# A change to a kernel

A Trainium2 kernel in raw Bass. Each change is traced through the code before it is run; then its result is given, and at the end why.

## The inputs

From the reference program:

~~~python
D_MODEL = 1024
BATCH = 1
SEQ = 1024
DEPTH = 2
HEAD_DIM = 64
ROPE_THETA = 10000.0
RMS_EPS = 1e-6
MIX_HALF = D_MODEL // 2
A_HEADS = MIX_HALF // HEAD_DIM
A_KV_HEADS = 2
IDX_HEADS = 8
IDX_DIM = 64
DSA_TOPK = 256
Q_BLOCK = 128
B_HEAD_DIM = 128
B_HEADS = MIX_HALF // B_HEAD_DIM
B_CHUNK = 64
C_WIDTH = MIX_HALF
C_BLOCKS = 8
C_BLOCK_W = C_WIDTH // C_BLOCKS
CONV_WIDTH = 4
RG_C = 8.0
D_HEADS = MIX_HALF // HEAD_DIM
D_KV_HEADS = 2
WINDOW = 128
MLP_HIDDEN = 4 * D_MODEL
N_EVEN = (DEPTH + 1) // 2
N_ODD = DEPTH // 2
EVEN_SPLITS = (A_HEADS * HEAD_DIM, A_KV_HEADS * HEAD_DIM, A_KV_HEADS * HEAD_DIM,
               IDX_HEADS * IDX_DIM, IDX_DIM, IDX_HEADS,
               MIX_HALF, MIX_HALF, MIX_HALF, MIX_HALF)
ODD_SPLITS = (C_WIDTH, C_WIDTH, D_HEADS * HEAD_DIM, D_KV_HEADS * HEAD_DIM, D_KV_HEADS * HEAD_DIM)
kernel_name = 'hybrid_dsa_hgrn2_rglru_swa_trunk'
~~~

The reference program's inputs, by name, type and shape:

~~~text
x: float32 [1, 1024, 1024]
positions: int32 [1, 1024]
norm_mix_g: float32 [2, 1024]
norm_mlp_g: float32 [2, 1024]
even_w_in: float32 [1, 1024, 3400]
even_w_out: float32 [1, 1024, 1024]
a_q_norm_g: float32 [1, 64]
a_k_norm_g: float32 [1, 64]
b_lb_logits: float32 [2, 512]
b_out_norm_g: float32 [1, 128]
odd_w_in: float32 [1, 1024, 1792]
odd_w_out: float32 [1, 1024, 1024]
c_conv_w: float32 [1, 4, 512]
c_conv_b: float32 [1, 512]
c_rgate_w: float32 [1, 8, 64, 64]
c_rgate_b: float32 [1, 512]
c_igate_w: float32 [1, 8, 64, 64]
c_igate_b: float32 [1, 512]
c_lambda: float32 [1, 512]
d_q_norm_g: float32 [1, 64]
d_k_norm_g: float32 [1, 64]
d_sinks: float32 [1, 8]
mlp_w_up: float32 [2, 1024, 4096]
mlp_w_down: float32 [2, 4096, 1024]
~~~

## The kernel

This version passes the check below. Parts that the changes do not touch are left out, as marked.

~~~python
from contextlib import ExitStack
import math
import numpy as np
import concourse.bass as bass
from concourse import mybir
ALU = mybir.AluOpType
ACT = mybir.ActivationFunctionType
AX_X = mybir.AxisListType.X
F32 = mybir.dt.float32
F32R = mybir.dt.float32r
BF16 = mybir.dt.bfloat16
F16 = mybir.dt.float16
# ... lines 13 to 16 left out
P = 128
S = 1024
D = 1024
T = S // P
KC = D // P
HT = S // 2
HID = 4 * D
HD = 64
NH = 8
TOPK = 256
EPS = 1e-6
# ... lines 28 to 33 stand in the diff
C_G, C_X, D_Q, D_K, D_V = 0, 512, 1024, 1536, 1664
R_GMIX, R_GMLP, R_CONVB, R_RB, R_IB, R_LAM, R_CONVW, R_LB, R_GB, R_AQ, R_AK, R_DQ, R_DK = (
# ... lines 36 to 47 left out
    def link(self, instruction):
        self.wait(self.mark(instruction))
def build(nc, a, inv_freq, out):
    with ExitStack() as ctx:
        base = (nc.sbuf_base + 31) // 32 * 32
        KB = 1024
        def at(name, off, shape, dt=F32):
            return nc.alloc_sbuf_tensor_at(name, shape, dt, offset=base + off)
        def sem(name):
            return ctx.enter_context(nc.semaphore(name))
        R_H, R_WH, R_WL, R_RAW, R_X, R_U, R_C = 0, 64 * KB, 96 * KB, 128 * KB, 136 * KB, 168 * KB, 200 * KB
        M1, M2 = R_WH + 16 * KB, R_WL + 16 * KB
        h_hi = at("h_hi", R_H, [P, KC, S], F32R)
        h_lo = at("h_lo", R_H + 32 * KB, [P, KC, S], F32R)
        w_hi = at("w_hi", R_WH, [P, 8, 1024], F32R)
        w_lo = at("w_lo", R_WL, [P, 8, 1024], F32R)
        w_raw = at("w_raw", R_RAW, [P, 2, 1024])
# ... lines 65 to 70 stand in the diff
            co[0] += (cols * size + 31) // 32 * 32
            return t
# ... lines 73 to 93 left out
        SCOFF = [0, 128]
# ... lines 95 to 175 left out
        ub = at("ub", R_C, [P, 2, HT])
        ps = ctx.enter_context(nc.psum_tensor("ps", [P, 8, 512], F32))
# ... lines 178 to 199 left out
        MIX1 += [("dk", 0, cols(w1, D_K)), ("dv", 0, cols(w1, D_V))]
# ... lines 201 to 218 stand in the diff
                    return m
            return None
        def by_heads(n):
            return U_OUT0 <= n < U_OUT0 + 4 or U_OUT1 + 4 <= n < U_OUT1 + 8
        def dmas_of(n):
            if by_heads(n):
                return 2
            if n < U_OUT0:
                return len(MIX0[n][2])
# ... lines 228 to 237 stand in the diff
        (const_landed, cs_saved, cs_landed, consts_built, tables_arg, tables_ready, ct_turned, ct_ready, small_arg,
         small_exp, n_sd, n_xn, n_turned, n_hi, n_lo, proj_done, proj_free, down_done, x_added, u_hi_ready, u_squared, u_ready,
# ... lines 240 to 242 left out
         oc_hi, oc_lo, out_saved) = (sem(n) for n in (
# ... lines 244 to 249 left out
        ik_hi, ik_lo, iq_hi, iq_lo = (sem(n) for n in ("ik_hi", "ik_lo", "iq_hi", "iq_lo"))
        iq_moved = [sem("iq_moved0"), sem("iq_moved1")]
# ... lines 252 to 280 left out
        H_MLP0 = 2 * len(MIX0)
# ... lines 282 to 288 stand in the diff
        def rope_index(layer, kind, j, hf):
            return ROPE0.index((kind, j, hf)) if layer == 0 else len(ROPE0) + ROPE1.index((kind, j, hf))
        def sq_index(layer, kind, j, hf):
            order = [r for r in (ROPE0, ROPE1)[layer] if r[0] in ("aq", "ak", "dq", "dk")]
            return 10 * layer + order.index((kind, j, hf))
        def unit_used(n):
            if n < U_OUT0:
                return proj_done, 2 * n + 2
# ... lines 297 to 311 stand in the diff
            i = (p - SC_FIRST) * SC_PER
# ... lines 313 to 333 left out
        MAX_BANKS = [(0, 1, 4, 7), (0, 1)]
# ... lines 335 to 361 left out
        def block_outputs(layer, q):
            return slice(None), slice(4 * layer, 4 * layer + 4), query_cols(q)
        @block.sync
        def _(sp):
            def load_unit(n, pieces):
                if n >= 2:
# ... lines 368 to 374 stand in the diff
                if t == 0:
                    sp.dma_start(gain0[:], a["norm_mix_g"][0:1, :].to_broadcast((P, D))).then_inc(gain_landed, 16)
            for n in range(2):
                load_unit(n, MIX0[n][2])
            def rows_of(r, ap):
                sp.dma_start(crow[r:r + ap.shape[0], 0:ap.shape[1]], ap).then_inc(const_landed, 16)
# ... lines 381 to 393 left out
            for n, (_, _, pieces) in enumerate(MIX0):
                if n >= 2:
                    load_unit(n, pieces)
                if n == 3:
                    sp.wait_ge(tables_ready, 2)
                    sp.dma_start(scr_cs[:, 0, :], cosT[:]).then_inc(cs_saved, 16)
                    sp.dma_start(scr_cs[:, 1, :], sinT[:]).then_inc(cs_saved, 16)
            def load_out(first, w, before_fifth):
                for j in range(N_OUT):
                    n = first + j
                    if j == 4:
                        sp.wait_ge(*before_fifth)
                    if not by_heads(n):
                        load_unit(n, [(None, w[0, j * P:(j + 1) * P, :])])
                        continue
                    sp.wait_ge(w_ready, n - 1)
                    for g in range(2):
                        r = j // 4 * 512 + g * 4 * HD + j % 4 * HD
# ... lines 412 to 428 stand in the diff
                load_unit(U_MIX1 + n, pieces)
                if n == 1:
                    sp.wait_ge(gw_zero, 1)
                    for i, w in enumerate(("c_rgate_w", "c_igate_w")):
                        blocks = a[w][0].rearrange("(n two) c d -> two c n d", two=2)
                        for par in range(2):
                            rows_ = slice(par * HD, par * HD + HD)
                            sp.dma_start(gw[rows_, 4 * i:4 * i + 4, rows_], blocks[par]).then_inc(gw_landed, 16)
# ... lines 437 to 443 stand in the diff
        def _(pool):
            own = Count(pool, own_pool)
            g = nc.gpsimd
            ones = onec[:].to_broadcast((P, 1024))
            def window_and_causal_masks():
                own.link(g.memset(cbias[:], 0.0))
                own.link(g.affine_select(out=cbias[:, 0:P], in_=cbias[:, 0:P], compare_op=ALU.is_gt, fill=-BIG,
                                         base=0, pattern=[[1, P]], channel_multiplier=-1))
                return g.affine_select(out=cbias[:, P:2 * P], in_=cbias[:, P:2 * P], compare_op=ALU.is_ge,
# ... lines 453 to 461 stand in the diff
                g.tensor_tensor(w_hi[:, k, :], w_raw[:, n % 2, :], ones, ALU.mult).then_inc(w_hi_ready, 1)
            def split_low(n):
                k = slot_of(n)
                pool.wait_ge(w_hi_ready, n + 1)
                g.tensor_tensor(w_lo[:, k, :], w_raw[:, n % 2, :], w_hi[:, k, :].bitcast(F32),
                                ALU.subtract).then_inc(w_ready, 1)
# ... lines 468 to 486 stand in the diff
                                     pattern=[[-1, P]], channel_multiplier=1))
            for h in range(2):
                own.link(g.memset(head_ones[h * HD:(h + 1) * HD, h * HD:(h + 1) * HD], 1.0))
            for c, k0, v in ((0, 32, -1.0), (32, 0, 1.0), (64, 96, -1.0), (96, 64, 1.0)):
                own.link(g.affine_select(out=rot[:, c:c + 32], in_=rot[:, c:c + 32], compare_op=ALU.not_equal,
# ... lines 492 to 517 left out
            def attention(layer, PF, PH, PL, diag):
# ... lines 519 to 530 left out
                for n in range(STEPS[layer]):
# ... lines 532 to 540 left out
                    if u is not None and u % 2:
                        q = u // 2
                        dst = block_outputs(layer, q)
# ... lines 544 to 558 left out
            for n in range(7 * T):
# ... lines 560 to 575 left out
                if l == L_SPLIT:
# ... lines 577 to 582 left out
                    else:
# ... lines 584 to 590 stand in the diff
                    pool.wait_ge(n_turned, 48)
# ... lines 592 to 595 left out
            pool.wait_ge(att["pv_done"], len(TILES[0]) + len(TILES[1]))
# ... lines 597 to 607 stand in the diff
        @block.scalar
        def _(act):
            own = Count(act, own_act)
            s = nc.scalar
            def norm(phase):
                def high(t):
                    for b in range(2):
                        act.wait_ge(n_turned, phase * 16 + 2 * t + b + 1)
# ... lines 616 to 644 left out
            def rope_part(layer, kind, j, hf, p):
# ... lines 646 to 649 left out
                src = ps[:, p % 4, :]
# ... lines 651 to 672 left out
            def attention(layer, Q, QS, K, KS, V, VH, PF, PH):
# ... lines 674 to 718 left out
                for n in range(STEPS[layer]):
# ... lines 720 to 732 left out
                    if u is not None:
# ... lines 734 to 738 left out
                        s.activation(oz[half(g), q % 2, :], ps[half(1 - g), 5 + g, :], ACT.Copy).then_inc(att["o_copied"], 1)
                    q = block_begun(layer, n)
                    if q is not None:
                        if layer == 0 and q + 3 < T:
                            signs(q + 3)
                        if q >= 1 and q + NQ - 1 < T:
                            query_high(q + NQ - 1)
# ... lines 746 to 763 stand in the diff
                    act.wait_ge(sc_done, max(n for n, i in enumerate(SC_ITEMS) if i[0] == q - 2) + 1)
                for par in range(2):
                    part = slice(par * HD, par * HD + HD)
                    s.activation(iqS[q % 2][part, par:8:2, :], iqT[part, :, q * P:(q + 1) * P], ACT.Copy) \
                        .then_inc(iq_hi, 1)
            def index_query_move(q):
                act.wait_ge(iq_lo, q - 1)
                for par in range(2):
                    part, other = slice(par * HD, par * HD + HD), slice((1 - par) * HD, (1 - par) * HD + HD)
# ... lines 773 to 835 left out
            for kind, j, _ in MIX0[11:]:
# ... lines 837 to 840 left out
                for hf in range(2):
                    tk = slice(hf * HT, (hf + 1) * HT)
                    src = ps[:, p % 4, :]
# ... lines 844 to 884 left out
            for n in range(HG_SLOTS):
# ... lines 886 to 909 left out
                if d is not None:
# ... lines 911 to 913 left out
                    s.activation(ps[:, 7, :], ps[:, 5, :], ACT.Square).then_inc(hg["o_sq"], 1)
# ... lines 915 to 920 left out
                if d is not None:
                    act.wait_ge(hg["o_full"], d + 1)
                    s.activation(h_hi[:, 4:8, d * P:(d + 1) * P], heads(vB[:, d, :]), ACT.Copy).then_inc(hg["o_hi"], 1)
            act.wait_ge(hg["o_lo"], T)
# ... lines 925 to 933 stand in the diff
                act.wait_ge(gate_done, j + 1)
# ... lines 935 to 947 left out
            for kind, j, _ in MIX1:
                for hf in range(2):
                    tk = slice(hf * HT, (hf + 1) * HT)
                    src = ps[:, p % 4, :]
# ... lines 952 to 978 left out
            for j in range(4):
                s.activation(h_hi[:, j, :], oc[:, j, :], ACT.Copy).then_inc(oc_hi, 1)
            act.wait_ge(oc_lo, 4)
# ... lines 982 to 988 stand in the diff
            v = nc.vector
            def norm_tile(phase, t):
                bufs = XN[phase]
                buf = bufs[t % len(bufs)]
                dve.wait_ge(n_sd, 8 * phase + t + 1)
                own.link(v.reciprocal(rstd[:, t:t + 1], sd[:, t:t + 1]))
                if t >= len(bufs):
                    dve.wait_ge(n_turned, 16 * phase + 2 * (t - len(bufs)) + 2)
# ... lines 997 to 1001 left out
            def norm_low(phase, t):
                for b in range(2):
                    dve.wait_ge(n_hi, 16 * phase + 2 * t + b + 1)
                    if phase == 0:
                        dst = slice(t * P, (t + 1) * P)
# ... lines 1007 to 1010 left out
                    for k in range(4):
                        kc = 4 * b + k
                        dst = slice(t * P, (t + 1) * P)
# ... lines 1014 to 1018 left out
            def add_bank(g, i, t, hf, first_x=None):
                dve.wait_ge(down_done, i + (g + 1))
                if first_x is not None:
                    dve.wait_ge(*first_x)
                dst = x[:, t, hf * HT:(hf + 1) * HT]
                v.tensor_tensor(dst, ps[:, 4 + g % 4, :], dst, ALU.add).then_inc(x_added, 1)
            def add_and_norm(phase, g0, first_x=False):
                for t in range(T + 1):
                    if t < T:
                        for hf in range(2):
                            add_bank(g0 + 2 * t + hf, 0, t, hf, (x_landed[t], 32) if first_x else None)
                        norm_tile(phase, t)
                    if t >= 1:
                        norm_low(phase, t - 1)
# ... lines 1033 to 1054 left out
            l0, l1, lam = cT[:, R_LB:R_LB + 4], cT[:, R_LB + 4:R_LB + 8], cT[:, R_LAM:R_LAM + 4]
# ... lines 1056 to 1077 left out
            def rotate(layer, kind, j, hf):
# ... lines 1079 to 1087 left out
                if kind in ("ak", "dk"):
# ... lines 1089 to 1091 left out
                    dst = (kT if layer == 0 else dkT)[:, tk]
                    v.tensor_tensor(dst, t2[:, b, :], key_rms[layer][:], ALU.mult).then_inc(rope_done, 1)
                else:
                    dst = {"iq": iqT, "aq": qT, "dq": dqT}[kind][:, j, tk] if kind != "ik" else ikT[:, tk]
# ... lines 1096 to 1365 left out
            for n in range(HG_SLOTS):
# ... lines 1367 to 1422 left out
                if 0 <= c < T:
# ... lines 1424 to 1433 left out
                    dve.wait_ge(hg["att"], i + 1)
                    dve.wait_ge(hg["att_read"], i)
# ... lines 1436 to 1461 stand in the diff
                dve.wait_ge(proj_free, H_MIX1 + 4 * j + 2)
                if j:
                    dve.wait_ge(gate_done, j)
                link(v.tensor_scalar(xc[:], xpad[:, 0:S], w[0], cT[:, R_CONVB + j:R_CONVB + j + 1], ALU.mult, ALU.add))
# ... lines 1466 to 1502 left out
            for t in range(T):
# ... lines 1504 to 1512 stand in the diff
            def turn(phase, t):
                bufs = XN[phase]
                buf = bufs[t % len(bufs)]
                pe.wait_ge(n_xn, 8 * phase + t + 1)
                for b in range(2):
                    if t >= 2:
                        pe.wait_ge(n_lo, 16 * phase + 2 * (t - 2) + b + 1)
# ... lines 1520 to 1523 left out
            def products(out_, lhs, rhs, first, last):
                (ah, al), (bh, bl) = lhs, rhs
                t_.matmul(out_, ah, bh, start=first, stop=False)
                t_.matmul(out_, ah, bl, start=False, stop=False)
                return t_.matmul(out_, al, bh, start=False, stop=last)
            def project(p, slot, hf, between=None):
                for k in range(KC):
                    if between is not None:
                        between(k)
                    ws, hs = slice(k * P, (k + 1) * P), slice(hf * HT, (hf + 1) * HT)
                    ins = products(ps[:, p % 4, :], (w_hi[:, slot, ws], w_lo[:, slot, ws]),
                                   (h_hi[:, k, hs], h_lo[:, k, hs]), k == 0, k == KC - 1)
                ins.then_inc(proj_done, 1)
# ... lines 1537 to 1542 left out
            def down(src, slots, g, i16, t, w_last=None, k0=0):
                for hf in range(2):
                    if g + hf >= 4:
                        pe.wait_ge(x_added, i16 + (g + hf - 3))
                    ts_, cs = slice(t * P, (t + 1) * P), slice(hf * HT, (hf + 1) * HT)
                    for k, slot in enumerate(slots):
                        if w_last is not None and k == len(slots) - 1:
                            pe.wait_ge(w_ready, w_last)
                        ins = products(ps[:, 4 + (g + hf) % 4, :], (src[0][:, k0 + k, ts_], src[1][:, k0 + k, ts_]),
                                       (w_hi[:, slot, cs], w_lo[:, slot, cs]), k == 0, k == len(slots) - 1)
                    ins.then_inc(down_done, 1)
            def out_projection(phase, n0, g0):
                pe.wait_ge(w_ready, n0 + 7)
# ... lines 1556 to 1560 left out
            def out_projection_by_halves(phase, n0, g0):
                pe.wait_ge(w_ready, n0 + 4)
                for t in range(T):
                    down((h_hi, h_lo), list(range(4)), g0 + 2 * t, 0, t)
                pe.wait_ge(w_ready, n0 + 8)
                for t in range(T + 2):
                    if t < T:
# ... lines 1568 to 1587 stand in the diff
                r = rope_index(layer, kind, j, hf)
                pe.wait_ge(proj_free, p + 1)
# ... lines 1590 to 1626 left out
            def attention(layer, QS, QL, KS, VH, VL, PH, PL, diag, identb, nearb):
# ... lines 1628 to 1673 left out
                def outputs(n):
# ... lines 1675 to 1683 left out
                    out_, cs = ps[:, 5 + g, :], slice((3 * kb + g) * HD, (3 * kb + g + 2) * HD)
# ... lines 1685 to 1776 left out
            for n in range(HG_SLOTS):
# ... lines 1778 to 1821 left out
                if d is not None:
                    pe.wait_ge(hg["o_norm"], d + 1)
                    for h in range(4):
                        hs = slice(h * P, (h + 1) * P)
                        ins = t_.transpose(ps[:, 7, hs], vB[:, d, hs], ident[:])
                    ins.then_inc(hg["o_turned"], 1)
# ... lines 1828 to 1840 stand in the diff
            pending = None
            def gate_products(j):
                pe.wait_ge(conv_done, j + 1)
                if j == 0:
                    pe.wait_ge(gw_landed, 64)
                    pe.wait_ge(x_added, G_OUT1)
# ... lines 1847 to 1868 left out
            pe.wait_ge(proj_free, H_MLP1)
            attention(1, QS1, QL1, KS1, VH1, VL1, PH1, PL1, diag1, identb1, nearb1)
            pe.wait_ge(oc_lo, 4)
# ... lines 1872 to 1880 stand in the diff
def kernel(**inputs):
# ... lines 1882 to 1896 left out
~~~

## The check

Each version is built for the chip and then run in the instruction-level simulator with its race detector on. The run must end, and the outputs must be finite and agree with the reference within bounds. A version can fail by a data race, a semaphore race, a deadlock, NaN or inf, wrong values, a read of memory that it has not written, or a refusal by the build. The simulator fills memory that was never written with NaN and refuses most reads of bytes that still belong to an earlier tile. The race detector takes semaphore waits and drains, with what follows from them, as order. Queue order serves between TensorE's matmuls and transposes, except in the row-tile case below; on another engine it does not order a compute instruction's write after an earlier compute instruction's read, whatever the distance. It also counts as data races, when nothing orders them, two engines on one PSUM bank and 32-partition quadrant, reads included; two matmuls from different row tiles of one tiling mode into one bank and quadrant; and two Pool instructions in which different Q7 cores both read or both write the same 16 partitions, the cores being counted from each operand's start partition. A wait on an engine's compute instruction covers its earlier compute instructions. Most reads of SBUF or PSUM bytes last written under another tensor's name are refused, padding included.

## Change 1, to the kernel above

~~~diff
--- before.py
+++ after.py
@@ -28,6 +28,8 @@
 BIG = 1e30
 MLP_GROUP = 4
 MLP_ITERS = HID // P // MLP_GROUP
+S_UNITS, S_SUMS, S_ITERS = 4 + 7, 4 * 7, MLP_ITERS - 1
+MLP_UNITS, MLP_SUMS = S_UNITS * S_ITERS + 8, S_SUMS * S_ITERS + 16
 A_Q, A_K, A_V = 0, 512, 640
 I_Q, I_K = 768, 1280
 B_Q, B_F, B_I, B_G = 1352, 1864, 2376, 2888
@@ -65,6 +67,15 @@
         x = at("x_res", R_X, [P, T, D])
         u_hi = at("u_hi", R_U, [P, MLP_GROUP, S], F32R)
         u_lo = at("u_lo", R_U + 16 * KB, [P, MLP_GROUP, S], F32R)
+        raws = [w_raw[:, 0, :], w_raw[:, 1, :]] + [at(f"w_raw{i}", o, [P, 1024])[:] for i, o in
+                                                   ((2, R_WH + 20 * KB), (3, R_WL + 20 * KB))]
+        u_all = at("u_all", R_U, [P, MLP_GROUP, S])
+        uo = [R_U + 16 * KB, R_U + 24 * KB, R_WL + 24 * KB]
+        uo_hi = [at(f"uo_hi{i}", o, [P, 2, HT], F32R) for i, o in enumerate(uo)]
+        uo_lo = [at(f"uo_lo{i}", o + 4 * KB, [P, 2, HT], F32R) for i, o in enumerate(uo)]
+        w_sum = at("w_sum", R_WL, [P, 8, 1024])
+        uo_sum = at("uo_sum", uo[0] + 4 * KB, [P, 2, HT])
+        shared = at("shared", R_WH + 24 * KB, [P, 4, HT])
         co = [R_C]
         def const(name, cols, dt=F32, size=4):
             t = at(name, co[0], [P, cols], dt)
@@ -201,18 +212,25 @@
         N_OUT = KC
         U_OUT0 = len(MIX0)
         U_MLP0 = U_OUT0 + N_OUT
-        U_MIX1 = U_MLP0 + 8 * MLP_ITERS
+        U_MIX1 = U_MLP0 + MLP_UNITS
         U_OUT1 = U_MIX1 + len(MIX1)
         U_MLP1 = U_OUT1 + N_OUT
-        U_ALL = U_MLP1 + 8 * MLP_ITERS
+        U_ALL = U_MLP1 + MLP_UNITS
+        LAST_SLOTS = (1, 2, 3, 0, 4, 5, 1, 2)
         def slot_of(n):
             if n < U_OUT0:
                 return n % 4
+            if n < U_MLP0:
+                return n - U_OUT0
             if n < U_MIX1:
-                return (n - U_OUT0) % 8
+                return LAST_SLOTS[n - U_MIX1] if n >= U_MIX1 - 8 else None
             if n < U_OUT1:
                 return (n - U_MIX1) % 4
-            return (n - U_OUT1) % 8
+            if n < U_MLP1:
+                return n - U_OUT1
+            return LAST_SLOTS[n - U_ALL] if n >= U_ALL - 8 else None
+        def in_halves(n):
+            return U_MLP0 <= n < U_MIX1 - 8 or U_MLP1 <= n < U_ALL - 8
         def before_in_slot(n):
             for m in range(n - 1, -1, -1):
                 if slot_of(m) == slot_of(n):
@@ -228,10 +246,16 @@
             if U_MIX1 <= n < U_OUT1:
                 return len(MIX1[n - U_MIX1][2])
             return 1
-        landed = []
+        landed, landed_mlp, so_far = [], {}, [0, 0, 0, 0]
         for n in range(U_ALL):
-            landed.append((landed[n - 2] if n > 1 else 0) + 16 * dmas_of(n))
-        raw_landed = [sem("raw_landed0"), sem("raw_landed1")]
+            if n in (U_MLP0, U_MLP1):
+                landed_mlp[n] = list(so_far)
+                so_far = [c + 32 * S_ITERS for c in so_far]
+            if not in_halves(n):
+                so_far[n % 2] += 16 * dmas_of(n)
+            landed.append(so_far[n % 2])
+        raw_landed = [sem(f"raw_landed{i}") for i in range(4)]
+        sums_ready, shared_zero, u_positive = sem("sums_ready"), sem("shared_zero"), sem("u_positive")
         w_hi_ready, w_ready = sem("w_hi_ready"), sem("w_ready")
         x_landed = [sem(f"x_landed{t}") for t in range(T)]
         own_act, own_dve, own_pool = sem("own_act"), sem("own_dve"), sem("own_pool")
@@ -282,7 +306,7 @@
         H_MIX1 = H_MLP0 + 2 * MLP_GROUP * MLP_ITERS
         H_MLP1 = H_MIX1 + 2 * len(MIX1)
         G_OUT0, G_MLP0 = 0, 16
-        G_OUT1 = G_MLP0 + 16 * MLP_ITERS
+        G_OUT1 = G_MLP0 + MLP_SUMS
         G_MLP1 = G_OUT1 + 32
         ROPE0 = [(k, j, hf) for k, j, _ in MIX0 if k in ("iq", "ik", "aq", "ak") for hf in range(2)]
         ROPE1 = [(k, j, hf) for k, j, _ in MIX1 if k in ("dq", "dk") for hf in range(2)]
@@ -297,15 +321,31 @@
             if n < U_MLP0:
                 return down_done, G_OUT0 + 16
             if n < U_MIX1:
-                i, j = divmod(n - U_MLP0, 8)
-                return (proj_done, H_MLP0 + 8 * i + 2 * j + 2) if j < 4 else (down_done, G_MLP0 + 16 * i + 16)
+                j = n - (U_MIX1 - 8)
+                return (proj_done, H_MLP0 + 8 * S_ITERS + 2 * j + 2) if j < 4 else (down_done, G_OUT1)
             if n < U_OUT1:
                 return proj_done, H_MIX1 + 2 * (n - U_MIX1) + 2
             if n < U_MLP1:
                 return down_done, G_OUT1 + (16 if n < U_OUT1 + 4 else 32)
-            i, j = divmod(n - U_MLP1, 8)
-            return (proj_done, H_MLP1 + 8 * i + 2 * j + 2) if j < 4 else (down_done, G_MLP1 + 16 * i + 16)
+            j = n - (U_ALL - 8)
+            return (proj_done, H_MLP1 + 8 * S_ITERS + 2 * j + 2) if j < 4 else (down_done, G_MLP1 + MLP_SUMS)
+        S_TARGETS = (((1, 1), (1, 0)), ((1, 0),), (None,), (None, (0, 0)), ((0, 0),), ((1, 1), (0, 1)), ((0, 1),))
+        S_SLOTS = (4, 0, 1, 2, 3, 4, 0)
+        S_UP = ((1, 1), (2, 1), (3, 1), (0, 1), (0, 0), (1, 0), (2, 0), (3, 0))
+        S_OPERAND = (0, 1, 2, 0, 1, 2, 0)
+        def quarter(hf, c):
+            return u_all[:, 2 * c:2 * c + 2, hf * HT:(hf + 1) * HT]
+        def mlp_base(layer):
+            return ((H_MLP0, G_MLP0, U_MLP0, 0, 0, 0), (H_MLP1, G_MLP1, U_MLP1, 7 * S_ITERS + 8, 4 * S_ITERS + 8, 4 * S_ITERS))[layer]
         SC_ITEMS = [(q, bk, h) for q in range(2, T) for bk in range((q * P + P + 511) // 512) for h in range(NH)]
+        def last_uses(n):
+            for first, layer in ((U_MLP0, 0), (U_MLP1, 1)):
+                j = n - first - S_UNITS * S_ITERS
+                if 0 <= j < 6:
+                    end = mlp_base(layer)[1] + S_SUMS * S_ITERS
+                    return [(down_done, end - (16, 12, 8, 0, 4, 4)[j])]
+            m = before_in_slot(n)
+            return [] if m is None else [unit_used(m)]
         SC_FIRST, SC_HALVES = 12, 8
         SC_PER = -(-len(SC_ITEMS) // SC_HALVES)
         def sc_items(p):
@@ -368,7 +408,9 @@
                     sp.wait_ge(w_ready, n - 1)
                 dst = w_raw[:, n % 2, :].rearrange("p (k c) -> p k c", k=KC)
                 for where, src in pieces:
-                    d = dst[:, :, where] if where is not None else w_raw[:, n % 2, :]
+                    d = w_raw[:, n % 2, :]
+                    if len(src.shape) == 3:
+                        d = dst if where is None else dst[:, :, where]
                     sp.dma_start(d, src).then_inc(raw_landed[n % 2], 16)
             for t in range(T):
                 sp.dma_start(x[:, t, :], a["x"][0, t * P:(t + 1) * P, :]).then_inc(x_landed[t], 16)
@@ -412,17 +454,24 @@
                         sp.dma_start(w_raw[half(g), n % 2, :], w[0, r:r + HD, :]).then_inc(raw_landed[n % 2], 16)
             def load_mlp(first, layer):
                 up = a["mlp_w_up"][layer].rearrange("(k p) c -> p k c", p=P)
-                with sp.Fori(0, MLP_ITERS) as i:
-                    for j in range(8):
-                        n = first + j
-                        sp.wait_ge(w_ready, 8 * i + n - 1)
-                        if j < 4:
-                            dst = w_raw[:, n % 2, :].rearrange("p (k c) -> p k c", k=KC)
-                            src = up[:, :, bass.ds((4 * i + j) * P, P)]
-                        else:
-                            dst = w_raw[:, n % 2, :]
-                            src = a["mlp_w_down"][layer, bass.ds((4 * i + j - 4) * P, P), :]
-                        sp.dma_start(dst, src).then_inc(raw_landed[n % 2], 16)
+                dn = a["mlp_w_down"][layer].rearrange("(k p) c -> p k c", p=P)
+                sp.wait_ge(w_ready, first)
+                sp.wait_ge(down_done, mlp_base(layer)[1])
+                with sp.Fori(0, S_ITERS) as i:
+                    for r, j in enumerate((1, 2, 3, 0)):
+                        sp.wait_ge(w_ready, S_UNITS * i + (first + r - 3))
+                        sp.dma_start(raws[r].rearrange("p (k c) -> p k c", k=KC), up[:, :, bass.ds((4 * i + j) * P, P)]) \
+                            .then_inc(raw_landed[r], 16)
+                    for r, (k, c) in enumerate(((0, 0), (1, 0), (0, 1), (1, 1))):
+                        sp.wait_ge(w_ready, S_UNITS * i + (first + r + 1))
+                        sp.dma_start(raws[r].rearrange("p (k c) -> p k c", k=2),
+                                     dn[:, bass.ds(4 * i + 2 * k, 2), c * HT:(c + 1) * HT]).then_inc(raw_landed[r], 16)
+                for j in range(8):
+                    n, k = first + S_UNITS * S_ITERS + j, 4 * S_ITERS + j % 4
+                    if j < 4:
+                        load_unit(n, [(None, up[:, :, k * P:(k + 1) * P])])
+                    else:
+                        load_unit(n, [(None, dn[:, k, :])])
             load_out(U_OUT0, a["even_w_out"], (att["o_lo"], T))
             load_mlp(U_MLP0, 0)
             for n, (_, _, pieces) in enumerate(MIX1):
@@ -437,7 +486,7 @@
             load_out(U_OUT1, a["odd_w_out"], (att["o_lo"], 2 * T))
             load_mlp(U_MLP1, 1)
             for t in range(T):
-                sp.wait_ge(x_added, G_MLP1 + 16 * MLP_ITERS - 16 + 2 * t + 2)
+                sp.wait_ge(x_added, G_MLP1 + S_SUMS * S_ITERS + 2 * t + 2)
                 sp.dma_start(out[0, t * P:(t + 1) * P, :], x[:, t, :]).then_inc(out_saved, 16)
             sp.wait_ge(out_saved, 16 * T)
         @block.gpsimd
@@ -453,9 +502,8 @@
                                        fill=-BIG, base=0, pattern=[[-1, P]], channel_multiplier=1)
             def split_high(n, extra=None):
                 pool.wait_ge(raw_landed[n % 2], landed[n])
-                m = before_in_slot(n)
-                if m is not None:
-                    pool.wait_ge(*unit_used(m))
+                for used in last_uses(n):
+                    pool.wait_ge(*used)
                 if extra is not None:
                     pool.wait_ge(*extra)
                 k = slot_of(n)
@@ -468,19 +516,51 @@
             def split_unit(n, extra=None):
                 split_high(n, extra)
                 split_low(n)
-            def split_mlp(first, group0):
-                with pool.Fori(0, MLP_ITERS) as i:
-                    for j in range(8):
-                        n = first + j
-                        pool.wait_ge(raw_landed[n % 2], 64 * i + landed[n])
-                        used, v = unit_used(n)
-                        step = 8 if used is proj_done else 16
-                        pool.wait_ge(used, step * i + v - step)
-                        pool.wait_ge(down_done, group0)
-                        g.tensor_tensor(w_hi[:, j, :], w_raw[:, n % 2, :], ones, ALU.mult).then_inc(w_hi_ready, 1)
-                        pool.wait_ge(w_hi_ready, 8 * i + n + 1)
-                        g.tensor_tensor(w_lo[:, j, :], w_raw[:, n % 2, :], w_hi[:, j, :].bitcast(F32),
-                                        ALU.subtract).then_inc(w_ready, 1)
+            def split_mlp(layer):
+                h0, g0, n0, u0, _, s0 = mlp_base(layer)
+                l0 = landed_mlp[n0]
+                def operand_low(i, k, source):
+                    o = S_OPERAND[k]
+                    pool.wait_ge(u_hi_ready, 7 * i + (u0 + k + 1))
+                    g.tensor_tensor(uo_lo[o][:], source, uo_hi[o][:].bitcast(F32), ALU.subtract).then_inc(u_ready, 1)
+                def low(i, order, slot, source):
+                    pool.wait_ge(w_hi_ready, S_UNITS * i + (n0 + order))
+                    g.tensor_tensor(w_lo[:, slot, :], source, w_hi[:, slot, :].bitcast(F32), ALU.subtract) \
+                        .then_inc(w_ready, 1)
+                def fp32(slot):
+                    return w_sum[:, slot, :]
+                pool.wait_ge(down_done, g0)
+                g.memset(shared[:], 0.0).then_inc(shared_zero, 1)
+                with pool.Fori(0, S_ITERS) as i:
+                    for r, j in enumerate((1, 2, 3, 0)):
+                        low(i, r + 1, j, raws[r])
+                    for r in (2, 3):
+                        pool.wait_ge(raw_landed[r], 32 * i + (l0[r] + 32))
+                    pool.wait_ge(down_done, S_SUMS * i + (g0 - 4))
+                    g.tensor_tensor(fp32(S_SLOTS[0]), raws[3], raws[2], ALU.subtract).then_inc(sums_ready, 1)
+                    pool.wait_ge(raw_landed[0], 32 * i + (l0[0] + 32))
+                    pool.wait_ge(sums_ready, 4 * i + (s0 + 1))
+                    g.tensor_tensor(raws[2], raws[2], raws[0], ALU.subtract).then_inc(sums_ready, 1)
+                    low(i, 5, S_SLOTS[0], fp32(S_SLOTS[0]))
+                    pool.wait_ge(sums_ready, 4 * i + (s0 + 2))
+                    pool.wait_ge(proj_done, 8 * i + (h0 + 6))
+                    g.tensor_tensor(fp32(S_SLOTS[2]), raws[3], raws[2], ALU.subtract).then_inc(sums_ready, 1)
+                    pool.wait_ge(raw_landed[1], 32 * i + (l0[1] + 32))
+                    pool.wait_ge(sums_ready, 4 * i + (s0 + 3))
+                    g.tensor_tensor(fp32(S_SLOTS[1]), raws[1], fp32(S_SLOTS[2]), ALU.subtract).then_inc(sums_ready, 1)
+                    pool.wait_ge(sums_ready, 4 * i + (s0 + 4))
+                    low(i, 7, S_SLOTS[1], fp32(S_SLOTS[1]))
+                    low(i, 6, S_SLOTS[2], fp32(S_SLOTS[2]))
+                    low(i, 8, S_SLOTS[3], raws[0])
+                    low(i, 9, S_SLOTS[4], raws[1])
+                    operand_low(i, 3, quarter(0, 0))
+                    low(i, 10, S_SLOTS[5], raws[2])
+                    operand_low(i, 4, quarter(0, 1))
+                    low(i, 11, S_SLOTS[6], raws[3])
+                    operand_low(i, 5, quarter(1, 0))
+                    operand_low(i, 6, ub[:])
+                for n in range(n0 + S_UNITS * S_ITERS, n0 + MLP_UNITS):
+                    split_unit(n)
             for t, v in ((ident, 0.0), (head_ones, 0.0), (rot, 0.0), (epsc, EPS), (onec, 1.0)):
                 own.link(g.memset(t[:], v))
             own.link(g.affine_select(out=ident[:], in_=ident[:], compare_op=ALU.not_equal, fill=1.0, base=0,
@@ -584,7 +664,7 @@
                         split_low(unit)
             pool.wait_ge(hg["att_read"], 8 * T)
             window_and_causal_masks().then_inc(consts_built, 1)
-            split_mlp(U_MLP0, G_OUT0 + 16)
+            split_mlp(0)
             for n in range(U_MIX1, U_OUT1 + 4):
                 split_unit(n)
                 if n == U_MIX1:
@@ -597,11 +677,11 @@
             pool.wait_ge(att["o_lo"], 2 * T)
             for n in range(U_OUT1 + 4, U_OUT1 + 8):
                 split_unit(n)
-            split_mlp(U_MLP1, G_OUT1 + 32)
+            split_mlp(1)
         def x_ready(phase, t):
             if phase == 0:
                 return x_landed[t], 16
-            g0 = {1: G_OUT0, 2: G_MLP0 + 16 * (MLP_ITERS - 1), 3: G_OUT1 + 16}[phase]
+            g0 = {1: G_OUT0, 2: G_MLP0 + S_SUMS * S_ITERS, 3: G_OUT1 + 16}[phase]
             return x_added, g0 + 2 * t + 2
         GAIN = [R_GMIX, R_GMLP, R_GMIX + 8, R_GMLP + 8]
         XN = [[xn, xn2], [xn, xn2], [xn], [xn, xn2]]
@@ -746,18 +826,74 @@
                             query_copy(q + NQ - 1)
                     if layer == 1 and n + 1 in FIRST[1][1:T]:
                         sink_exps(TILES[1][n][0] + 1)
-            def mlp(h0, g0, layer):
-                with act.Fori(0, MLP_ITERS) as i:
-                    for p in range(2 * MLP_GROUP):
-                        j, hf = divmod(p, 2)
-                        act.wait_ge(proj_done, 8 * i + (h0 + p + 1))
-                        act.wait_ge(down_done, 16 * i + (g0 - 16 + 8 * (hf + 1)))
-                        if p >= 2:
-                            act.wait_ge(u_ready, 8 * i + (64 * layer + p - 1))
-                        s.activation(ub[:, p % 2, :], ps[:, (h0 + p) % 4, :], ACT.Relu).then_inc(proj_free, 1)
-                        act.wait_ge(proj_free, 8 * i + (h0 + p + 1))
-                        s.activation(u_hi[:, j, hf * HT:(hf + 1) * HT], ub[:, p % 2, :], ACT.Square) \
-                            .then_inc(u_hi_ready, 1)
+            def mlp(layer):
+                h0, g0, n0, u0, q0, s0 = mlp_base(layer)
+                l0 = landed_mlp[n0]
+                def weights(slot, source):
+                    s.activation(w_hi[:, slot, :], source, ACT.Copy).then_inc(w_hi_ready, 1)
+                def operand(k, source):
+                    s.activation(uo_hi[S_OPERAND[k]][:], source, ACT.Copy).then_inc(u_hi_ready, 1)
+                def fp32(slot):
+                    return w_sum[:, slot, :]
+                def relu(i, p):
+                    j, hf = S_UP[p]
+                    act.wait_ge(proj_done, 8 * i + (h0 + p + 1))
+                    s.activation(u_all[:, j, hf * HT:(hf + 1) * HT], ps[:, (h0 + p) % 4, :], ACT.Relu).then_inc(u_positive, 1)
+                act.wait_ge(down_done, g0)
+                with act.Fori(0, S_ITERS) as i:
+                    def sums_at(k):
+                        act.wait_ge(down_done, S_SUMS * i + (g0 + k))
+                    for r, j in enumerate((1, 2, 3, 0)):
+                        act.wait_ge(raw_landed[r], 32 * i + (l0[r] + 16))
+                        sums_at((-16, -12, -8, 0)[r])
+                        weights(j, raws[r])
+                    for p in range(3):
+                        relu(i, p)
+                    act.wait_ge(proj_free, 8 * i + (h0 + 3))
+                    operand(1, quarter(1, 1))
+                    act.wait_ge(sums_ready, 4 * i + (s0 + 1))
+                    weights(S_SLOTS[0], fp32(S_SLOTS[0]))
+                    for p in range(3, 6):
+                        relu(i, p)
+                    act.wait_ge(u_squared, 4 * i + (q0 + 1))
+                    operand(0, uo_sum[:])
+                    relu(i, 6)
+                    act.wait_ge(u_squared, 4 * i + (q0 + 2))
+                    operand(2, ub[:])
+                    act.wait_ge(sums_ready, 4 * i + (s0 + 3))
+                    weights(S_SLOTS[2], fp32(S_SLOTS[2]))
+                    act.wait_ge(sums_ready, 4 * i + (s0 + 4))
+                    weights(S_SLOTS[1], fp32(S_SLOTS[1]))
+                    for k in (3, 4):
+                        if k == 4:
+                            relu(i, 7)
+                        act.wait_ge(raw_landed[k - 3], 32 * i + (l0[k - 3] + 32))
+                        act.wait_ge(proj_done, 8 * i + (h0 + 4 + k))
+                        weights(S_SLOTS[k], raws[k - 3])
+                    sums_at(4)
+                    operand(3, quarter(0, 0))
+                    weights(S_SLOTS[5], raws[2])
+                    act.wait_ge(proj_free, 8 * i + (h0 + 8))
+                    sums_at(8)
+                    operand(4, quarter(0, 1))
+                    act.wait_ge(raw_landed[3], 32 * i + (l0[3] + 32))
+                    weights(S_SLOTS[6], raws[3])
+                    sums_at(12)
+                    operand(5, quarter(1, 0))
+                    act.wait_ge(u_squared, 4 * i + (q0 + 4))
+                    sums_at(16)
+                    operand(6, ub[:])
+                h1, u1, q1 = h0 + 8 * S_ITERS, u0 + 7 * S_ITERS, q0 + 4 * S_ITERS
+                act.wait_ge(u_ready, u1)
+                act.wait_ge(down_done, g0 + S_SUMS * S_ITERS)
+                for p in range(2 * MLP_GROUP):
+                    j, hf = divmod(p, 2)
+                    act.wait_ge(proj_done, h1 + p + 1)
+                    if p >= 2:
+                        act.wait_ge(u_ready, u1 + p - 1)
+                    s.activation(ub[:, p % 2, :], ps[:, (h1 + p) % 4, :], ACT.Relu).then_inc(proj_free, 1)
+                    act.wait_ge(proj_free, h1 + p + 1)
+                    s.activation(u_hi[:, j, hf * HT:(hf + 1) * HT], ub[:, p % 2, :], ACT.Square).then_inc(u_hi_ready, 1)
             p, nv = 0, 0
             def index_query_high(q):
                 if q >= 4:
@@ -925,9 +1061,9 @@
             for t in range(T):
                 act.dma_start(x[:, t, :], a["x"][0, t * P:(t + 1) * P, :]).then_inc(x_landed[t], 16)
             norm(1)
-            mlp(H_MLP0, G_MLP0, 0)
+            mlp(0)
             norm(2)
-            act.wait_ge(down_done, G_MLP0 + 16 * MLP_ITERS)
+            act.wait_ge(down_done, G_OUT1)
             act.dma_start(cosT[:], scr_cs[:, 0, :]).then_inc(cs_landed, 16)
             act.dma_start(sinT[:], scr_cs[:, 1, :]).then_inc(cs_landed, 16)
             def gates(j):
@@ -982,7 +1118,7 @@
             act.wait_ge(rope_done, len(ROPE0) + len(ROPE1))
             attention(1, dqT, QS1, dkT, KS1, dv, VH1, PF1, PH1)
             norm(3)
-            mlp(H_MLP1, G_MLP1, 1)
+            mlp(1)
         @block.vector
         def _(dve):
             own = Count(dve, own_dve)
@@ -1436,26 +1572,63 @@
                     v.copy_predicated(heads(acc[:, c % 2, :]), lmask[:, l, :].unsqueeze(1).to_broadcast((P, 4, P)),
                                       heads(ps[:, i % 4, :])).then_inc(hg["att_read"], 1)
             add_and_norm(1, G_OUT0, first_x=True)
-            def mlp_body(i8, layer):
+            def mlp_by_halves(layer):
+                h0, g0, n0, u0, q0, _ = mlp_base(layer)
+                def low(i, k, source):
+                    dve.wait_ge(u_hi_ready, 7 * i + (u0 + (2, 1, 3)[k]))
+                    o = S_OPERAND[k]
+                    v.tensor_tensor(uo_lo[o][:], source, uo_hi[o][:].bitcast(F32), ALU.subtract).then_inc(u_ready, 1)
+                def summed(i, n):
+                    dve.wait_ge(u_squared, 4 * i + (q0 + n))
+                s3 = uo_sum[:]
+                dve.wait_ge(shared_zero, layer + 1)
+                with dve.Fori(0, S_ITERS) as i:
+                    for p, (j, hf) in enumerate(S_UP):
+                        src = ps[:, (h0 + p) % 4, :]
+                        part = u_all[:, j, hf * HT:(hf + 1) * HT]
+                        dve.wait_ge(u_positive, 8 * i + (8 * S_ITERS * layer + p + 1))
+                        v.tensor_tensor(part, src, part, ALU.mult).then_inc(proj_free, 1)
+                        if p == 4:
+                            low(i, 1, quarter(1, 1))
+                        if p == 5:
+                            dve.wait_ge(proj_free, 8 * i + (h0 + 6))
+                            v.tensor_tensor(s3, quarter(0, 0), quarter(1, 0), ALU.subtract).then_inc(u_squared, 1)
+                            summed(i, 1)
+                            v.tensor_tensor(ub[:], quarter(1, 1), s3, ALU.subtract).then_inc(u_squared, 1)
+                            v.tensor_tensor(quarter(1, 0), quarter(1, 0), quarter(1, 1), ALU.add).then_inc(u_squared, 1)
+                            summed(i, 3)
+                            low(i, 0, s3)
+                    low(i, 2, ub[:])
+                    for k in range(7):
+                        for t in (0, 2):
+                            e = 4 * k + t
+                            dve.wait_ge(down_done, S_SUMS * i + (g0 + e + 2))
+                            for c in S_TARGETS[k]:
+                                dst = shared[:, t:t + 2, :] if c is None else                                     x[:, 4 * c[0] + t:4 * c[0] + t + 2, c[1] * HT:(c[1] + 1) * HT]
+                                bank = 4 + (g0 + e) % 4
+                                ins = v.tensor_tensor(dst, ps[:, bank:bank + 2, :], dst, ALU.add)
+                            ins.then_inc(x_added, 2)
+                        if k == 1:
+                            v.tensor_tensor(ub[:], quarter(0, 1), ub[:], ALU.subtract).then_inc(u_squared, 1)
+                dve.wait_ge(x_added, g0 + S_SUMS * S_ITERS)
+                for rows, fs in ((slice(0, 4), 1), (slice(4, 8), 0), (slice(4, 8), 1)):
+                    dst = x[:, rows, fs * HT:(fs + 1) * HT]
+                    own.link(v.tensor_tensor(dst, dst, shared[:], ALU.add))
+            def mlp_last(layer):
+                u1, q1 = mlp_base(layer)[3] + 7 * S_ITERS, mlp_base(layer)[4] + 4 * S_ITERS
                 for p in range(2 * MLP_GROUP):
                     j, hf = divmod(p, 2)
-                    dve.wait_ge(u_hi_ready, i8 + (64 * layer + p + 1))
+                    dve.wait_ge(u_hi_ready, u1 + p + 1)
                     v.tensor_tensor(ub[:, p % 2, :], ub[:, p % 2, :], ub[:, p % 2, :], ALU.mult) \
                         .then_inc(u_squared, 1)
-                    dve.wait_ge(u_squared, i8 + (64 * layer + p + 1))
+                    dve.wait_ge(u_squared, q1 + p + 1)
                     dst = slice(hf * HT, (hf + 1) * HT)
                     v.tensor_tensor(u_lo[:, j, dst], ub[:, p % 2, :], u_hi[:, j, dst].bitcast(F32), ALU.subtract) \
                         .then_inc(u_ready, 1)
-            def adds(i16, g0):
-                for t in range(T):
-                    for hf in range(2):
-                        add_bank(g0 + 2 * t + hf, i16, t, hf)
-            with dve.Fori(0, MLP_ITERS - 1) as i:
-                mlp_body(8 * i, 0)
-                adds(16 * i, G_MLP0)
-            mlp_body(8 * (MLP_ITERS - 1), 0)
-            add_and_norm(2, G_MLP0 + 16 * (MLP_ITERS - 1))
-            dve.wait_ge(down_done, G_MLP0 + 16 * MLP_ITERS)
+            mlp_by_halves(0)
+            mlp_last(0)
+            add_and_norm(2, G_MLP0 + S_SUMS * S_ITERS)
+            dve.wait_ge(down_done, G_OUT1)
             link(v.memset(xpad[:, 0:3], 0.0))
             def conv(j):
                 w = [cT[:, R_CONVW + 4 * k + j:R_CONVW + 4 * k + j + 1] for k in range(4)]
@@ -1504,9 +1677,11 @@
                 for hf in range(2):
                     add_bank(G_OUT1 + 2 * t + hf, 0, t, hf)
             add_and_norm(3, G_OUT1 + 16)
-            with dve.Fori(0, MLP_ITERS) as i:
-                mlp_body(8 * i, 1)
-                adds(16 * i, G_MLP1)
+            mlp_by_halves(1)
+            mlp_last(1)
+            for t in range(T):
+                for hf in range(2):
+                    add_bank(G_MLP1 + S_SUMS * S_ITERS + 2 * t + hf, 0, t, hf)
         @block.tensor
         def _(pe):
             t_ = nc.tensor
@@ -1568,20 +1743,43 @@
                         down((h_hi, h_lo), list(range(4, 8)), g0 + 16 + 2 * t, 0, t, k0=4)
                     if t >= 2:
                         turn(phase, t - 2)
-            def up_group(i8, h0, n0):
+            def mlp_by_halves(layer):
+                h0, g0, n0, u0, _, _ = mlp_base(layer)
+                with pe.Fori(0, S_ITERS) as i:
+                    for p, (j, hf) in enumerate(S_UP):
+                        if p < 4:
+                            pe.wait_ge(w_ready, S_UNITS * i + (n0 + p + 1))
+                        pe.wait_ge(proj_free, 8 * i + (h0 + p - 3))
+                        project(h0 + p, j, hf)
+                    for k in range(7):
+                        pe.wait_ge(w_ready, S_UNITS * i + (n0 + 5 + k))
+                        pe.wait_ge(u_ready, 7 * i + (u0 + max(k + 1, 2)))
+                        o, slot = S_OPERAND[k], S_SLOTS[k]
+                        for t in range(4):
+                            e, ts_ = 4 * k + t, slice(t * P, (t + 1) * P)
+                            pe.wait_ge(x_added, S_SUMS * i + (g0 + e - 3))
+                            for c in range(2):
+                                cs = slice(c * HT, (c + 1) * HT)
+                                ins = products(ps[:, 4 + (g0 + e) % 4, :], (uo_hi[o][:, c, ts_], uo_lo[o][:, c, ts_]),
+                                               (w_hi[:, slot, cs], w_lo[:, slot, cs]), c == 0, c == 1)
+                            ins.then_inc(down_done, 1)
+            def up_last(layer):
+                h1, n1 = mlp_base(layer)[0] + 8 * S_ITERS, mlp_base(layer)[2] + S_UNITS * S_ITERS
                 for p in range(2 * MLP_GROUP):
                     j, hf = divmod(p, 2)
                     if hf == 0:
-                        pe.wait_ge(w_ready, i8 + (n0 + j + 1))
-                    pe.wait_ge(proj_free, i8 + (h0 + p - 3))
-                    project(h0 + p, j, hf)
-            def down_group(i8, i16, g0, n0, layer, turns=None):
-                pe.wait_ge(w_ready, i8 + (n0 + 8))
-                pe.wait_ge(u_ready, i8 + (64 * layer + 7))
+                        pe.wait_ge(w_ready, n1 + j + 1)
+                    pe.wait_ge(proj_free, h1 + p - 3)
+                    project(h1 + p, slot_of(n1 + j), hf)
+            def down_last(layer, turns=None):
+                _, g0, n0, u0, _, _ = mlp_base(layer)
+                g1, n1, u1 = g0 + S_SUMS * S_ITERS, n0 + S_UNITS * S_ITERS, u0 + 7 * S_ITERS
+                pe.wait_ge(w_ready, n1 + 8)
+                pe.wait_ge(u_ready, u1 + 7)
                 for t in range(T):
                     if t == T // 2:
-                        pe.wait_ge(u_ready, i8 + (64 * layer + 8))
-                    down((u_hi, u_lo), [4, 5, 6, 7], g0 + 2 * t, i16, t)
+                        pe.wait_ge(u_ready, u1 + 8)
+                    down((u_hi, u_lo), [slot_of(n1 + 4 + j) for j in range(4)], g1 + 2 * t, 0, t)
                     if turns is not None and t >= 2:
                         turn(turns, t - 2)
             def rope_products(layer, kind, j, hf, p):
@@ -1828,13 +2026,10 @@
             pe.wait_ge(hg["o_lo"], T)
             out_projection(1, U_OUT0, G_OUT0)
             pe.wait_ge(n_lo, 32)
-            with pe.Fori(0, MLP_ITERS - 1) as i:
-                up_group(8 * i, H_MLP0, U_MLP0)
-                down_group(8 * i, 16 * i, G_MLP0, U_MLP0, 0)
-            e8, e16 = 8 * (MLP_ITERS - 1), 16 * (MLP_ITERS - 1)
-            up_group(e8, H_MLP0, U_MLP0)
+            mlp_by_halves(0)
+            up_last(0)
             pe.wait_ge(proj_free, H_MIX1)
-            down_group(e8, e16, G_MLP0, U_MLP0, 0, turns=2)
+            down_last(0, turns=2)
             turn(2, T - 2)
             turn(2, T - 1)
             pe.wait_ge(n_lo, 48)
@@ -1872,9 +2067,9 @@
             pe.wait_ge(att["o_lo"], 2 * T)
             out_projection_by_halves(3, U_OUT1, G_OUT1)
             pe.wait_ge(n_lo, 64)
-            with pe.Fori(0, MLP_ITERS) as i:
-                up_group(8 * i, H_MLP1, U_MLP1)
-                down_group(8 * i, 16 * i, G_MLP1, U_MLP1, 1)
+            mlp_by_halves(1)
+            up_last(1)
+            down_last(1)
 _INS = ["x", "positions", "norm_mix_g", "norm_mlp_g", "even_w_in", "even_w_out", "a_q_norm_g", "a_k_norm_g",
         "b_lb_logits", "b_out_norm_g", "odd_w_in", "odd_w_out", "c_conv_w", "c_conv_b", "c_rgate_w", "c_rgate_b",
         "c_igate_w", "c_igate_b", "c_lambda", "d_q_norm_g", "d_k_norm_g", "d_sinks", "mlp_w_up", "mlp_w_down"]
~~~

### Trace

1. The diff, in order:
   - Constants: 7 loop trips, 11 units and 28 sums per trip, 85 units and 212 sums per MLP.
   - New overlays: `raws[2]` on w_hi slot 5, `raws[3]` on w_lo slot 5, `u_all` on u_hi, `uo_hi/uo_lo` on u_lo and w_lo slots 6-7, `w_sum` on w_lo, `uo_sum` on uo_lo0, `shared` on w_hi slots 6-7.
   - `slot_of`, `landed`, `unit_used`, `last_uses` and the index bases are recounted. There are four raw_landed semaphores, plus sums_ready, shared_zero and u_positive.
   - SP loads by halves. Pool forms the weight sums and lows, ACT the highs and relu, DVE the squares, operand sums and adds. PE runs seven products per trip, then an ordinary last group.

2. Is the algebra right? Let A = `quarter(hf, c)` and B = `raws` (r0=B00, r1=B10, r2=B01, r3=B11).
   - Weights: slot 4 = B11-B01; raws[2] becomes T1 = B01-B00; slot 1 = T2 = B11-T1; slot 0 = B10-T2; then B00, B10, T1, B11.
   - Operands: A00-A10, A11, S2 = A11-(A00-A10), A00, A01, S1 = A10+A11, A01-S2.
   - `S_TARGETS` gives C00 = P3+P4. With shared = P2+P3: C10 = shared+P0+P1, C11 = shared+P0+P5, C01 = shared+P5+P6.
   - The closing adds put shared into exactly those three quarters. This is the Winograd form, so the values agree.

3. Counts per trip.
   - ACT's w_hi_ready increments run 1-4 for slots 1,2,3,0, then slots 4,1,0,2,3,4,0. Pool's `low` orders 5,7,6,8,9,10,11 match them. Pool's sixth w_ready is slot 0, which PE needs at k=1, and the seventh is slot 1 for k=2.
   - u_hi_ready and u_ready add 7, u_squared 4, sums_ready 4, u_positive 8, x_added 2 per pair.
   - Layer 1 bases are u0=57, q0=36, s0=28. G_OUT1=228 and G_MLP1=260 are divisible by 4, so the pairs are banks 4-5 and 6-7 in every trip.

4. Slot reuse. Loop slots 0-3 first hold the up weights.
   - Pool overwrites w_lo 1 and 0 after `proj_done, 8*i + (h0 + 6)`; slot 1 was last used at p=5, slot 0 at p=4. Slots 2 and 3 wait for h0+7 and h0+8, their last uses at p=6 and p=7.
   - T1 into slot 4 follows `sums_at(4)`; B11 into slot 0 follows `sums_at(8)`.
   - The next trip's up weights wait -16, -12, -8, 0: k=2 (slot 1), k=3 (slot 2), k=4 (slot 3), k=6 (slot 0). All are the last users.
   - The tail's `end-(16,12,8,0,4,4)` covers slots 1,2,3,0,4,5 likewise; j=6,7 find j=0,1 through `before_in_slot`.

5. Raw buffers. The up load of trip i≥1 waits 11i+first+r-3, the lows of orders 8, 9, 10, 11 that read raws 0-3. Down loads wait first+r+1, the up low of that buffer. The high is read before the low, because `low` waits w_hi_ready. For i=0 the standing waits on `first` and `down_done` free the overlays. The tail's `load_unit` wait of n-1 also places slot 5's later writes after the last reads of raws 2 and 3. Per-trip landing is 16 then 32 on each semaphore, with the second load ordered after the first landed.

6. Names and in-place hazards. `w_sum` slots are written before ACT reads them under that name; PE reads w_lo only after `low`. `uo_sum` is written by DVE, read by ACT, and replaced as uo_lo0 after u_hi_ready 2. DVE's ub computation reads s3 first, and `summed(i, 3)` closes that write after read. Pool's in-place raws[2] waits sums_ready 1. T4 reads slot 1 before low 6 rewrites it, closed by sums_ready 4. `shared` is zeroed in each layer and DVE waits shared_zero.

7. Operand readiness. quarter(1,1) is p=1,2, covered by proj_free h0+3; s3 needs p=0,3,4,5, covered by h0+6; quarter(0,1) is p=6,7, covered by h0+8 for ACT. DVE's own reading at k==1 is ordered by this chain: PE's e=4 waits x_added g0+1, an increment that follows all earlier DVE work, and DVE then waits down_done. operand(3..6) wait 4, 8, 12, 16 sums, freeing operand buffers 0,1,2,0.

8. Do DVE adds race each other? C10 is written at e=0 for k=0 and again at e=4. DVE waits down_done g0+6; PE's e=5 waited x_added g0+2, after the first add. The same distance separates P2/P3 and P3/P4. Each bank pair is rewritten only after its add, so no bank is shared. After the loop `own.link` orders the shared adds before later reads of x.

9. u_ready has two incrementers. Can Pool's k=3 increment come before DVE's k=2 increment?
   - ACT's operand(3) waits only for k=0 sums, so those two increments are not mutually ordered.
   - PE's k=0 and k=1 waits are for 2, supplied by DVE's lows 1 and 0; Pool's low 3 follows k=0.
   - Before PE waits for 3 at k=2, its k=1 wait on x_added has established a DVE add that follows low(2). DVE's three increments are therefore certain, and an early Pool one changes nothing. The wait for 4 then needs Pool's.
   - The crossing increment can still differ by schedule, which leaves a small detector risk.

10. Other shared semaphores. w_hi_ready passes from Pool to ACT after down_done g0, and back after low 11 waits for every ACT increment. proj_free passes from DVE to ACT after all sums. The last group's DVE u_ready follows ACT's wait for u1. These are ordered.

11. Deadlock. ACT's relu 0-5 need PE, which needs Pool's four lows. DVE's low 0 needs operand(0), which follows u_squared 1, raised earlier on DVE. ACT's k=0 wait needs w_ready 5 and u_ready 2, both already suppliable. Pool's low 10 gets w_hi 10 directly after operand 3; low 11 follows operand 4. Last-group waits start at finished totals. No cycle appears.

12. Legality. The two-bank DVE adds take one PSUM and one SBUF input, within the Trainium skill's PSUM rule of one PSUM tensor input. Pool touches SBUF only. `load_unit` chooses by rank, so dn[:, k, :] and up slices match their destinations. The new overlays sit in regions already reserved.

13. The forecast is a pass. The riskiest access is PE's reading of uo operand 2 at k=2 under the mixed u_ready count; `pe.wait_ge(x_added, S_SUMS * i + (g0 + e - 3))` at k=1 closes it. The remaining doubt is a semaphore race report on those unordered increments.

Verdict before the run: it passes the check (chance of passing: 73 in 100).

### Result

The version passed the check. It also gave the right result on a Trainium2 chip.

## Why change 1 passed

A near version was refused by the build:

~~~text
AssertionError: scalar_tensor_tensor: in0 and in1 cannot both be in PSUM; an instruction reads at most one non-scalar input from PSUM (copy one to SBUF first)
  line 2074, in kernel: build(nc, aps, inv_freq, out)
  line 1099, in build: @block.vector
  line 1612, in _: mlp_by_halves(0)
  line 1567, in mlp_by_halves: v.scalar_tensor_tensor(out=u_all[:, j, hf * HT:(hf + 1) * HT], in0=src, scalar=0.0, in1=src,
~~~

From that version to this one (the hunks that bear on the fault; 7 others are left out):

~~~diff
--- before.py
+++ after.py
@@ -254,5 +256,5 @@
             landed.append(so_far[n % 2])
         raw_landed = [sem(f"raw_landed{i}") for i in range(4)]
-        sums_ready, shared_zero = sem("sums_ready"), sem("shared_zero")
+        sums_ready, shared_zero, u_positive = sem("sums_ready"), sem("shared_zero"), sem("u_positive")
         w_hi_ready, w_ready = sem("w_hi_ready"), sem("w_ready")
         x_landed = [sem(f"x_landed{t}") for t in range(T)]
@@ -823,5 +835,9 @@
                     s.activation(uo_hi[S_OPERAND[k]][:], source, ACT.Copy).then_inc(u_hi_ready, 1)
                 def fp32(slot):
-                    return w_lo[:, slot, :].bitcast(F32)
+                    return w_sum[:, slot, :]
+                def relu(i, p):
+                    j, hf = S_UP[p]
+                    act.wait_ge(proj_done, 8 * i + (h0 + p + 1))
+                    s.activation(u_all[:, j, hf * HT:(hf + 1) * HT], ps[:, (h0 + p) % 4, :], ACT.Relu).then_inc(u_positive, 1)
                 act.wait_ge(down_done, g0)
                 with act.Fori(0, S_ITERS) as i:
@@ -832,10 +848,15 @@
                         sums_at((-16, -12, -8, 0)[r])
                         weights(j, raws[r])
+                    for p in range(3):
+                        relu(i, p)
                     act.wait_ge(proj_free, 8 * i + (h0 + 3))
                     operand(1, quarter(1, 1))
                     act.wait_ge(sums_ready, 4 * i + (s0 + 1))
                     weights(S_SLOTS[0], fp32(S_SLOTS[0]))
+                    for p in range(3, 6):
+                        relu(i, p)
                     act.wait_ge(u_squared, 4 * i + (q0 + 1))
-                    operand(0, uo_lo[0][:].bitcast(F32))
+                    operand(0, uo_sum[:])
+                    relu(i, 6)
                     act.wait_ge(u_squared, 4 * i + (q0 + 2))
                     operand(2, ub[:])
@@ -845,4 +866,6 @@
                     weights(S_SLOTS[1], fp32(S_SLOTS[1]))
                     for k in (3, 4):
+                        if k == 4:
+                            relu(i, 7)
                         act.wait_ge(raw_landed[k - 3], 32 * i + (l0[k - 3] + 32))
                         act.wait_ge(proj_done, 8 * i + (h0 + 4 + k))
@@ -1553,18 +1576,17 @@
                 h0, g0, n0, u0, q0, _ = mlp_base(layer)
                 def low(i, k, source):
-                    c = (0, 2, 1, 3, 4, 5, 6, 7)[k + 1] if k < 2 else k + 1
-                    dve.wait_ge(u_hi_ready, 7 * i + (u0 + c))
+                    dve.wait_ge(u_hi_ready, 7 * i + (u0 + (2, 1, 3)[k]))
                     o = S_OPERAND[k]
                     v.tensor_tensor(uo_lo[o][:], source, uo_hi[o][:].bitcast(F32), ALU.subtract).then_inc(u_ready, 1)
                 def summed(i, n):
                     dve.wait_ge(u_squared, 4 * i + (q0 + n))
-                s3 = uo_lo[0][:].bitcast(F32)
+                s3 = uo_sum[:]
                 dve.wait_ge(shared_zero, layer + 1)
                 with dve.Fori(0, S_ITERS) as i:
                     for p, (j, hf) in enumerate(S_UP):
                         src = ps[:, (h0 + p) % 4, :]
-                        dve.wait_ge(proj_done, 8 * i + (h0 + p + 1))
-                        v.scalar_tensor_tensor(out=u_all[:, j, hf * HT:(hf + 1) * HT], in0=src, scalar=0.0, in1=src,
-                                               op0=ALU.max, op1=ALU.mult).then_inc(proj_free, 1)
+                        part = u_all[:, j, hf * HT:(hf + 1) * HT]
+                        dve.wait_ge(u_positive, 8 * i + (8 * S_ITERS * layer + p + 1))
+                        v.tensor_tensor(part, src, part, ALU.mult).then_inc(proj_free, 1)
                         if p == 4:
                             low(i, 1, quarter(1, 1))
~~~

The square of the positive part could most easily have broken. VectorE may take only one tensor input from PSUM. The build's message states this, and the Trainium skill's PSUM page agrees, adding that a second such input is read as zeros with no error on trn2.

The near version computed it in one instruction, `v.scalar_tensor_tensor(out=u_all[...], in0=src, scalar=0.0, in1=src, ...)`, with `src = ps[:, (h0 + p) % 4, :]`. Both inputs were PSUM, and the message names that call in `mlp_by_halves(0)`.

Here `relu` on ScalarE copies the positive part into `u_all` in SBUF and raises `u_positive`. DVE then runs `v.tensor_tensor(part, src, part, ALU.mult).then_inc(proj_free, 1)`, with one PSUM and one SBUF input. `max(x, 0)` times `x` is the squared ReLU either way.

The extra reader of the bank is ordered. DVE waits `u_positive` at `8 * i + (8 * S_ITERS * layer + p + 1)`, so it reads after ACT, and PE refills the bank after `proj_free`. ACT issues `relu(i, 7)` before operand 3, so the eighth square does not wait on `sums_at(4)`.

The other differences between the two versions (among those printed, the buffer names) were never simulated, because the build refused the near version, so what they prevent is not shown.

The trace in hindsight. Step 12 cites the deciding rule, "one PSUM tensor input", but applies it only to the paired adds. It does not test `v.tensor_tensor(part, src, part, ALU.mult)`, the line that replaces the refused instruction, so the main operand risk closes only by extension. Steps 4 to 8 and 10 close the ordering risks, and the counts of steps 1 and 3 recompute: 85 units, 212 sums, bases 57, 36 and 28, `G_OUT1` 228, `G_MLP1` 260.

The pass settles for the checker the doubt in steps 9 and 13 about the `u_ready` increments of DVE and Pool: no semaphore race is reported.

To carry over. When a change lets VectorE compute straight from PSUM, check each tensor input of every such instruction, the same bank passed twice included: at most one may be in PSUM. Where a second engine first copies the value to SBUF, check the semaphore that orders the two readers of the bank.
